# A change to a kernel

A Trainium2 kernel in raw Bass. Each change is traced through the code before it is run; then its result is given, and at the end why.

## The inputs

From the reference program:

~~~python
D_MODEL = 1024
BATCH = 1
SEQ = 256
DEPTH = 1
GRID_W = 64
CTX_LEN = 256
EPS = 1e-6
RET_HEADS = 4
RET_QK_DIM = 128
RET_V_DIM = 256
RET_QK_WIDTH = RET_HEADS * RET_QK_DIM
RET_V_WIDTH = RET_HEADS * RET_V_DIM
RET_CHUNK = 128
ROPE_BASE = 10000.0
HY_WIDTH = 512
HY_SHORT = 3
HY_POS_DIM = 33
HY_BANDS = (HY_POS_DIM - 1) // 2
HY_FFN = 64
HY_DECAY_TARGET = 1e-2
HY_FAST_PCT = 0.3
HY_SLOW_PCT = 1.5
N_GROUPS = 4
EXPERTS_PER_GROUP = 8
N_EXPERTS = N_GROUPS * EXPERTS_PER_GROUP
TOP_K = 2
EXPERT_HIDDEN = 512
MOE_BLOCK = 128
IN_WIDTH = 2 * RET_QK_WIDTH + 2 * RET_V_WIDTH + 3 * HY_WIDTH + 2 * D_MODEL
IN_SPLITS = (RET_QK_WIDTH, 2 * RET_QK_WIDTH, 2 * RET_QK_WIDTH + RET_V_WIDTH, 2 * RET_QK_WIDTH + 2 * RET_V_WIDTH, 2 * RET_QK_WIDTH + 2 * RET_V_WIDTH + 3 * HY_WIDTH, 2 * RET_QK_WIDTH + 2 * RET_V_WIDTH + 3 * HY_WIDTH + D_MODEL)
DEPTH_2 = 2
GROUP_W = D_MODEL // N_GROUPS
HEAD_DIM = 64
N_HEADS = GROUP_W // HEAD_DIM
NA_WIN_ROWS = 8
NA_WIN_COLS = 16
def setup_inputs(seed=0):
    out = dict(first_inputs(seed))
    for name, value in second_inputs(seed + 1).items():
        if name != "x":
            out[name + "_2"] = value
    return out
def setup_inputs(seed=0):
    import zlib
    import numpy as np
    out = dict(_drawn_inputs(seed))
    spreads = {}
    factors = {'norm1_g': 3.118,
     'norm2_g': 2.702,
     'b_in': 4.908,
     'hy_conv_b': 6.227,
     'hy_ffn_b1': 8.0,
     'hy_ffn_freq': 7.681,
     'hy_ffn_b2': 8.0,
     'router_group_b': 8.0,
     'router_expert_b': 7.102,
     'norm1_g_2': 8.0,
     'norm2_g_2': 4.669,
     'na_rpb_2': 59.807,
     'sgu_ln_g_2': 8.0,
     'sgu_ln_b_2': 8.0,
     'sgu_b_2': 8.0,
     'diff_lq1_2': 8.0,
     'diff_lk1_2': 8.0,
     'diff_lq2_2': 8.0,
     'diff_lk2_2': 8.0,
     'diff_subln_g_2': 64.0,
     'final_g_2': 9.064}
    for name, (base, spread) in spreads.items():
        noise = np.random.default_rng([zlib.crc32(name.encode()), seed]).standard_normal(out[name].shape)
        drawn = base * np.exp(spread * noise) if base else spread * noise
        out[name] = jnp.asarray(drawn.astype(out[name].dtype))
    for name, factor in factors.items():
        out[name] = (out[name] * factor).astype(out[name].dtype)
    return out
~~~

## The kernel

This version passes the check below. Parts that the changes do not touch are left out, as marked.

~~~python
from contextlib import ExitStack, contextmanager
import math
import numpy as np
import concourse.bass as bass
from concourse import mybir
F32 = mybir.dt.float32
ALU = mybir.AluOpType
ACT = mybir.ActivationFunctionType
AX_X = mybir.AxisListType.X
P = 128
D = 1024
DT = D // P
T = 256
TT = T // P
# ... lines 15 to 25 left out
GROUPS = 4
PER_GROUP = 8
EXPERTS = GROUPS * PER_GROUP
HIDDEN = 512
HT = HIDDEN // P
CAP = 32
QUAD = 4
QUADS = EXPERTS // QUAD
# ... lines 34 to 48 left out
BASE = [("ident", 128), ("before", 128), ("iota", CAP)]
# ... lines 50 to 61 left out
def build(nc, a, out):
    ctx = ExitStack()
    with ctx:
        def sem(name):
            return ctx.enter_context(nc.semaphore(name))
        def sb(name, shape, scope=ctx):
            return scope.enter_context(nc.sbuf_tensor(name, shape, F32))
        bank = [ctx.enter_context(nc.psum_tensor(f"bank{i}", [P, 512], F32)) for i in range(8)]
# ... lines 70 to 111 left out
        CTX_ATTEND, CTX_OUT = 3 * 4 + 2, 6 * 4 + 2
# ... lines 113 to 211 left out
        def S(name):
            if name not in sems:
                if spare:
                    sems[name] = spare.pop()
                else:
                    sems[name] = sem(f"signal{made[0]}")
                    made[0] += 1
                counts[name] = 0
            return sems[name]
# ... lines 221 to 267 left out
        router_b = sb("router_b", [P, GROUPS + EXPERTS])
        router_g, router_e = conds, cond_pair[:, 0, :, :]
        ident = base[:, 0:P]
        def C0(name, n=None):
            o, w = base_at[name]
            return base[:, o:o + (w if n is None else n)]
# ... lines 274 to 323 left out
        def add_ada_bias(mod, lo, hi, bias):
            return nc.vector.tensor_tensor(mod[:, lo:hi, :], mod[:, lo:hi, :],
                                           bias.rearrange("p (i a) -> p i a", a=1).to_broadcast([P, hi - lo, 2]), ALU.add)
# ... lines 327 to 338 left out
        with ExitStack() as b1:
# ... lines 340 to 362 left out
            with ExitStack() as br:
# ... lines 364 to 367 left out
                with ExitStack() as qkv:
# ... lines 369 to 384 left out
                    PI_B = float(np.float32(np.round((two_pi - PI_A) * 2.0 ** 20) / 2.0 ** 20))
                    PI_C = float(np.float32(two_pi - PI_A - PI_B))
# ... lines 387 to 394 left out
                    for i in range(4):
                        evac.append(("v", lambda e, p, i=i: e.tensor_scalar(
                            kT[:, i, :], p, col("b_in", 4 + i), float(QK) ** -0.5, ALU.add, ALU.mult)))
# ... lines 398 to 455 left out
                    with stage() as block:
# ... lines 457 to 526 left out
                        def _(sp):
# ... lines 528 to 537 left out
                            sp.dma_start(rows[:, 0:QK_W + V_W], a["rows"][:, 0:QK_W + V_W].to_broadcast([P, QK_W + V_W]))\
# ... lines 539 to 542 left out
                        def _(dve):
# ... lines 544 to 571 left out
                            def by_l1(h):
                                dve.wait_ge(S("hy_l1"), h + 1)
                                do(nc.vector.reciprocal(bank[6 + h][:, :], bank[6 + h][:, :]))
# ... lines 575 to 584 left out
                                all_of(dve, *[nc.vector.tensor_scalar(D_of(h), two_tiles(E1("after")), log_g[:, h:h + 1], None,
                                                                      ALU.mult) for h in range(HEADS)])
# ... lines 587 to 607 left out
                            do(nc.vector.reciprocal(rstd[:, xs], rstd[:, xs]))
# ... lines 609 to 629 left out
                            do(nc.vector.reciprocal(rstd[:, cs], rstd[:, cs]))
# ... lines 631 to 650 left out
                        def _(act):
# ... lines 652 to 667 left out
                            act.dma_start(row("decay"), a["rows"][:, QK_W + V_W:].to_broadcast([P, 2 * HEADS]))\
# ... lines 669 to 673 left out
                            act.dma_start(router_b[:, :], a["router_rows"].to_broadcast([P, GROUPS + EXPERTS]))\
# ... lines 675 to 741 left out
                    with stage() as block:
# ... lines 743 to 880 left out
                        def _(dve):
# ... lines 882 to 892 left out
                            def gain_of(mod, sc, g, n):
                                do(stt(out=gain[:, :, n:n + 1], in0=mod[:, sc:sc + 8, n:n + 1], scalar=1.0,
                                       in1=g.rearrange("p (k a) -> p k a", a=1), op0=ALU.add, op1=ALU.mult))
                            for d in range(2):
                                for t in range(TT):
                                    for h in range(HEADS):
                                        nc.vector.tensor_scalar(KD[:, 2 * d + t, h * QK:(h + 1) * QK],
                                                                Kc[:, t, h * QK:(h + 1) * QK],
                                                                k_decay[:, d, h, t:t + 1], float(QK) ** -0.5,
                                                                ALU.mult, ALU.mult).then_inc(S("k_decayed"), 1)
                            bc = lambda r: r.rearrange("p (a t) -> p a t", a=1).to_broadcast([P, 2, T])
# ... lines 904 to 929 left out
                            def read_out(h):
                                r = ret_r[:, h, :]
                                dve.wait_ge(S("ret_root"), h + 1)
                                all_of(dve, nc.vector.reciprocal(r, r))
# ... lines 934 to 975 left out
                            do(nc.vector.reciprocal(rstd[:, cs], rstd[:, cs]))
# ... lines 977 to 1052 left out
        with ExitStack() as b2:
# ... lines 1054 to 1060 left out
            weight = sb("weight", [P, TT, EXPERTS], b2)
            chosen = sb("chosen", [P, TT, EXPERTS], b2)
            over = sb("over", [P, TT, EXPERTS], b2)
            flag = sb("flag", [P, 1], b2)
            flag_i = b2.enter_context(nc.sbuf_tensor("flag_i", [P, 1], mybir.dt.int32))
# ... lines 1066 to 1086 left out
            IN_TILE, OUT_TILE, FF1_TILE, FF2_TILE = 0, 18, 26, 58
# ... lines 1088 to 1092 left out
            yT_c = tmp[:, 0:4, :].rearrange("p a (b t) -> p (a b) t", t=T)
# ... lines 1094 to 1103 left out
            def evacuated_ctx(i):
                if i < OUT_TILE:
                    return K("evac_s"), i + 1
                if i < FF1_TILE:
                    return K("evac_v"), i - OUT_TILE + 1
                if i < FF2_TILE:
                    return K("evac_s"), OUT_TILE + i - FF1_TILE + 1
                return K("evac_v"), DT + i - FF2_TILE + 1
            def ctx_tile(pe, i, products, part=0, parts=1):
                b = i - 2 if i in (2, 3) else i - 4
                if b >= 0 and part == 0:
                    pe.wait_ge(*evacuated_ctx(b))
                for n, (w, x) in enumerate(products):
                    mm = pe.matmul(ctx_bank(i)[:, 0:T], w, x, start=part == n == 0,
                                   stop=part == parts - 1 and n == len(products) - 1)
                if part == parts - 1:
                    mm.then_inc(K("tile"), 1)
                return mm
# ... lines 1122 to 1125 left out
            def ctx_pe(pe, g, i):
# ... lines 1127 to 1130 left out
                if g < CTX_IN + 4:
                    n = 4 * (g + 1) + i
                    if n < OUT_TILE:
# ... lines 1134 to 1139 left out
                        if section in (0, 3, 5, 8):
                            ctx_tile(pe, n, [(hT[:, k, cs][:, m], w[:, k, :]) for k in range(DT)])
                        else:
                            ctx_tile(pe, n, [(w[:, k, m], hT[:, k, cs]) for k in range(DT)])
# ... lines 1144 to 1149 left out
                                mm = pe.matmul(bank[4 + j][:, :], aT_c[:, t, j * P:(j + 1) * P],
                                               C2("token_dft", t * 512, 512), start=t == 0, stop=t == 1)
                            mm.then_inc(K("tdft"), 1)
                    if g == 2 and i == 3:
                        pe.wait_ge(K("spec"), 2)
                        pe.wait_ge(K("evac_s"), 14)
                        for j in range(2):
                            for q in range(2):
                                mm = pe.matmul(bank[4 + j][:, 0:T], C2("channel_dft", q * P, P),
                                               spec_c[:, j, q * T:(q + 1) * T], start=q == 0, stop=q == 1)
                            mm.then_inc(K("cdft"), 1)
                    if g == 3 and i >= 2:
                        n = i - 2
                        pe.wait_ge(K("ln"), 1)
                        pe.wait_ge(K("evac_s"), 16)
                        for s in range(4):
                            o = (s % 2) * HD
                            mm = pe.matmul(bank[6 + n][o:o + HD, (s // 2) * P:(s // 2 + 1) * P],
                                           sv_c[:, n, s * HD:(s + 1) * HD], sgu_w[:, 0, s, :], start=True, stop=True)
                        mm.then_inc(K("sgu"), 1)
                elif 0 <= 4 * g + i - CTX_OUT < DT:
                    n = 4 * g + i - CTX_OUT
                    w = chunk_tile(c, GW)
# ... lines 1173 to 1180 stand in the diff
                    n = 4 * (g - CTX_FF1) + i
                    w = chunk_tile(c, GW)
                    if n == 0:
                        pe.wait_ge(K("h2"), DT)
                    ctx_tile(pe, FF1_TILE + n, [(w[:, k, m], hT[:, k, cs]) for k in range(DT)])
                    if i % 2 == 1:
                        freed[c] = (K("tile"), FF1_TILE + n + 1)
                elif g >= CTX_FF2:
                    n = g - CTX_FF2
                    w = chunk_tile(c, P)
                    if n == 0:
                        pe.wait_ge(K("ff"), 8 * (i + 1))
                    mm = ctx_tile(pe, FF2_TILE + n, [(w[:, 8 * (i % 2) + f, :], ff_c(8 * i + f)) for f in range(8)], i, 4)
                    if i == 1:
                        mm.then_inc(K("ff2_half"), 1)
                        freed[c] = (K("ff2_half"), n + 1)
                    if i == 3:
                        freed[c] = (K("tile"), FF2_TILE + n + 1)
            def ctx_act(act, g, i):
                if g < CTX_IN + 4:
                    n = 4 * (g + 1) + i
                    if n < OUT_TILE:
                        section, j = 2 * (g + 1) + i // 2, i % 2
# ... lines 1204 to 1231 left out
                    if g == 2 and i == 3:
                        for j in range(2):
                            act.wait_ge(K("cdft"), j + 1)
                            nc.scalar.copy(yT_c[:, j, :], bank[4 + j][:, 0:T]).then_inc(K("four"), 1)
# ... lines 1236 to 1243 left out
            def ctx_dve(dve, g, i):
                tt, ts = nc.vector.tensor_tensor, nc.vector.tensor_scalar
                if g == 0 and i == 0:
                    v = row2("lqk").rearrange("p (n w d) -> p n w d", w=2, d=DQ)
                    all_of(dve, tt(lam_tmp[:, :, :], v[:, :, 0, :], v[:, :, 1, :], ALU.mult))
                    nc.vector.tensor_reduce(lam_sum[:, :], lam_tmp[:, :, :], AX_X, ALU.add).then_inc(K("lam_sums"), 1)
                elif g == 0 and i == 2:
                    dve.wait_ge(K("lam_exp"), 1)
                    for l in range(LAYERS):
                        all_of(dve, tt(lam[:, l:l + 1], lam_sum[:, 2 * l + 1:2 * l + 2], lam_sum[:, 2 * l:2 * l + 1],
                                       ALU.subtract))
                        all_of(dve, ts(lam[:, l:l + 1], lam[:, l:l + 1], -lam_init[l], None, ALU.add))
# ... lines 1256 to 1259 left out
                elif g == 2 and i == 0:
                    mean, var = lnst_c[:, :, 0:1], lnst_c[:, :, 1:2]
                    dve.wait_ge(K("evac_s"), 12)
                    all_of(dve, nc.vector.tensor_reduce(mean, sv_c, AX_X, ALU.add))
                    all_of(dve, ts(mean, mean, 1.0 / GW, None, ALU.mult))
                    all_of(dve, tt(sv_c, sv_c, mean.to_broadcast([P, TT, GW]), ALU.subtract))
                    all_of(dve, tt(lnsq_c, sv_c, sv_c, ALU.mult))
                    nc.vector.tensor_reduce(var, lnsq_c, AX_X, ALU.add).then_inc(K("var"), 1)
                elif g == 2 and i == 2:
                    var = lnst_c[:, :, 1:2]
                    over_rows = lambda nm: row2(nm, 0, GW).rearrange("p (a c) -> p a c", a=1).to_broadcast([P, TT, GW])
                    dve.wait_ge(K("std"), 1)
                    all_of(dve, nc.vector.reciprocal(var, var))
                    all_of(dve, tt(sv_c, sv_c, var.to_broadcast([P, TT, GW]), ALU.mult))
                    all_of(dve, tt(sv_c, sv_c, over_rows("ln_g"), ALU.mult))
                    tt(sv_c, sv_c, over_rows("ln_b"), ALU.add).then_inc(K("ln"), 1)
                elif g == 3 and i >= 2:
# ... lines 1277 to 1283 left out
                    tt(yT_c[:, 4:6, n * P:(n + 1) * P], s, su_c[:, :, n * P:(n + 1) * P], ALU.mult)
                elif 0 <= 4 * g + i - CTX_OUT < DT:
                    n = 4 * g + i - CTX_OUT
                    dve.wait_ge(K("tile"), OUT_TILE + n + 1)
                    nc.vector.scalar_tensor_tensor(out=cT[:, n, :], in0=ctx_bank(OUT_TILE + n)[:, 0:T],
# ... lines 1289 to 1300 left out
            def attend_pe(pe, s):
                if s < UNITS:
                    kind, h, t = unit(s)
                    if s == 0:
                        pe.wait_ge(*evacuated_ctx(OUT_TILE - 1))
                    if s >= 2:
                        pe.wait_ge(K("exp"), 2 * (s - 1))
                    if s == 1:
                        pe.wait_ge(S("moe_added"), DT)
                    for m in range(2):
                        if kind == "na":
                            r, j, q, k = slice(m * HD, (m + 1) * HD), h, naq_c, nak
                        else:
                            o = (h % 2) * HD + m * DQ
                            r, j, q, k = slice(o, o + DQ), h // 2, dfq_c, dfk
                        pe.matmul(score_bank(s, m), q[r, j, t * P:(t + 1) * P], k[r, j, cs],
                                  start=True, stop=True).then_inc(K("score"), 1)
                if s - 3 in PAIR_END:
                    pair = PAIR_END.index(s - 3)
                    v = nav if pair < 2 else dfv
                    pe.wait_ge(K("pt"), s - 2)
                    if pair >= 1:
                        pe.wait_ge(K("y"), pair)
                    for j in range(2):
                        for m in range(2):
                            o = (2 * (pair % 2) + m) * HD
                            mm = pe.matmul(bank[7][m * HD:(m + 1) * HD, (pair % 2) * T:(pair % 2 + 1) * T],
                                           v[:, 2 + j, o:o + HD], probT[:, m, j, :], start=j == 0, stop=j == 1)
                    mm.then_inc(K("o"), 1)
                if 2 <= s < UNITS + 2:
                    u = s - 2
                    kind = unit(u)[0]
                    pe.wait_ge(K("p"), u + 1)
                    if u == 0:
                        pe.wait_ge(K("sgu_out"), 2)
                    else:
                        pe.wait_ge(K("pt"), u)
                    for m in range(2 if kind == "na" else 1):
                        for j in range(2):
                            mm = pe.transpose(bank[6][:, (2 * m + j) * P:(2 * m + j + 1) * P],
                                              prob[u % 2][:, m, j * P:(j + 1) * P], ident)
                    mm.then_inc(K("turn"), 1)
            def attend_dve(dve, s):
                if s < UNITS:
                    for m in range(2):
                        dve.wait_ge(K("score"), 2 * s + m + 1)
                        nc.vector.tensor_reduce(stat[:, s % 2, 0, m:m + 1], score_bank(s, m),
                                                AX_X, ALU.min).then_inc(K("max"), 1)
                if 1 <= s <= UNITS:
# ... lines 1350 to 1352 left out
                    all_of(dve, nc.vector.reciprocal(r, stat[:, u % 2, 1, :]))
# ... lines 1354 to 1359 left out
                                                            ALU.mult, ALU.mult))
                        nc.vector.scalar_tensor_tensor(out=p[:, 0, :], in0=p[:, 0, :], scalar=r[:, 0:1], in1=p[:, 1, :],
                                                       op0=ALU.mult, op1=ALU.add).then_inc(K("p"), 1)
            def attend_act(act, s):
                if s < UNITS:
                    if s >= 2:
                        act.wait_ge(K("turn"), s - 1)
                    for m in range(2):
                        act.wait_ge(K("max"), 2 * s + m + 1)
                        nc.scalar.activation(prob[s % 2][:, m, :], score_bank(s, m), ACT.Exp,
                                             scale=-1.0, bias=stat[:, s % 2, 0, m:m + 1],
                                             accum_out=stat[:, s % 2, 1, m:m + 1]).then_inc(K("exp"), 1)
                if s - 3 in PAIR_END:
                    pair = PAIR_END.index(s - 3)
                    act.wait_ge(K("o"), pair + 1)
                    nc.scalar.copy(yT_c[:, (2, 3, 6, 7)[pair], :], bank[7][:, (pair % 2) * T:(pair % 2 + 1) * T])\
                        .then_inc(K("y"), 1)
                if 2 <= s < UNITS + 2:
                    kind, h, t = unit(s - 2)
                    act.wait_ge(K("turn"), s - 1)
                    if kind == "na":
                        nc.scalar.copy(probT[:, :, :, t * P:(t + 1) * P],
                                       bank[6][:, :].rearrange("p (m j i) -> p m j i", m=2, i=P)).then_inc(K("pt"), 1)
# ... lines 1383 to 1392 stand in the diff
                if g == CTX_FF1 - 1 and n == 1:
                    pe.wait_ge(K("n2_sq"), DT)
                    for k in range(DT):
                        mm = pe.matmul(bank[6][:, 0:T], ones[:, :], sq_c[:, k, :], start=k == 0, stop=k == DT - 1)
                    mm.then_inc(K("n2_sum"), 1)
            def ctx_act_beside(act, g, n):
                if 0 <= 4 * g + n - CTX_ATTEND < 8:
                    for s in range(2 * (4 * g + n - CTX_ATTEND), 2 * (4 * g + n - CTX_ATTEND) + 2):
                        attend_act(act, s)
                if g == 5 and n == 2:
                    act.wait_ge(K("y"), 4)
                    nc.scalar.activation(dsq_c.rearrange("p (j t) -> p j t", j=2), yT_c[:, 6:8, :], ACT.Square)\
                        .then_inc(K("dsq"), 1)
                if g == 6 and n == 0:
                    act.wait_ge(K("dsum"), 1)
                    nc.scalar.activation(dsq_c, bank[4][:, :], ACT.Sqrt, bias=eps[:, 0:1]).then_inc(K("droot"), 1)
                if g == CTX_FF1 - 1 and n == 1:
                    act.wait_ge(K("n2_sum"), 1)
                    nc.scalar.activation(rstd[:, cs], bank[6][:, 0:T], ACT.Sqrt, bias=eps[:, 0:1], scale=1.0 / D)\
                        .then_inc(K("n2_root"), 1)
                if g == CTX_FF1 - 1 and n == 2:
                    for k in range(DT):
                        act.wait_ge(K("n2_unit"), k + 1)
                        nc.scalar.activation(hT[:, k, cs], hT[:, k, cs], ACT.Identity, bias=mods[1][:, 24 + k, 1:2])\
                            .then_inc(K("h2"), 1)
            def ctx_dve_beside(dve, g, n):
                if 0 <= 4 * g + n - CTX_ATTEND < 8:
                    for s in range(2 * (4 * g + n - CTX_ATTEND), 2 * (4 * g + n - CTX_ATTEND) + 2):
                        if s != UNITS:
                            attend_dve(dve, s)
                if g == 6 and n == 0:
                    all_of(dve, nc.vector.tensor_scalar(gl_c[:, :], col("subln", 0), 1.0 - lam_init[0], None, ALU.mult))
                    dve.wait_ge(K("droot"), 1)
                    all_of(dve, nc.vector.reciprocal(dsq_c, dsq_c))
                    y = yT_c[:, 6:8, :]
# ... lines 1428 to 1430 left out
                if g == CTX_FF1 - 1 and n == 1:
# ... lines 1432 to 1435 left out
                    all_of(dve, nc.vector.reciprocal(rstd[:, cs], rstd[:, cs]))
# ... lines 1437 to 1440 left out
            NS = QUAD * CAP
            with ExitStack() as s:
                h_tok = sb("h_tok", [P, TT, D], s)
                pick = sb("pick", [P, TT, EXPERTS * CAP], s)
# ... lines 1445 to 1455 left out
                L = scratch(0, TT, GROUPS + EXPERTS)
                small = scratch(72, TT, 16)
                wide4 = [scratch(104 + 8 * i, TT, GROUPS) for i in range(3)]
                wide32 = [scratch(128 + 64 * i, TT, EXPERTS) for i in range(4)]
                rank = scratch(384, TT, EXPERTS)
                picked_w = tmp[:, 0:4, :].rearrange("p (t a) c -> p t (a c)", t=TT)
                logits = tmp[0:GROUPS + EXPERTS, 4, 0:T]
                squares = h_tok[:, :, :].rearrange("p t (a c) -> p (t a) c", c=T)
                weighted = pick[:, 0, 0:T]
                eps_squared, root_ready, gain_n3 = slots[:, 0:1], slots[:, 1:2], slots[:, 8:16]
                tail = Modulations([(at["ada2_tail"][0], mods[2][:, 0:4, :], 1)], bank[2:3], bank[3:4], [pick[:, 1, 0:T]],
# ... lines 1467 to 1475 left out
                def if_over(eng):
                    eng.wait_ge(S("flag_ready"), 1)
                    return eng.If(eng.value_load(flag_i[0:1, 0:1], min_val=0, max_val=1) > 0)
                ada = Modulations([(c, mods[1][:, 36 + 4 * n:40 + 4 * n, :], 1) for n, c in enumerate(at["ada2_router"][1:4])],
                                  bank[2:4], bank[4:6], [tmp[:, 0, :], tmp[:, 1, :]], ident)
                tok_bank = [bank[3], bank[2], bank[0], bank[1]]
                logits_t = bank[7][:, 0:TT * (GROUPS + EXPERTS)].rearrange("p (t n) -> p t n", t=TT)
                def four(b):
                    return b[:, :].rearrange("p (k c) -> p k c", k=4)
                def pieces_after(i):
                    return {1: (0, 1), 3: (2, 3)}.get(i, ())
                with stage() as block:
                    @block.tensor
                    def _(pe):
                        def gather(q):
                            if q >= 2:
                                pe.wait_ge(S("moe_added"), DT * (q - 1))
                            if q == 2:
                                pe.wait_ge(K("exp"), 2 * UNITS)
                            for k in range(DT):
                                for t in range(TT):
                                    mm = pe.matmul(side[k // 4][:, (k % 4) * NS:(k % 4 + 1) * NS],
                                                   h_tok[:, t, k * P:(k + 1) * P], pick[:, t, q * NS:(q + 1) * NS],
                                                   start=t == 0, stop=t == TT - 1)
                                if k % 4 == 3:
# ... lines 1501 to 1506 stand in the diff
                                for x in range(QUAD):
                                    mm = pe.matmul(up[m][x * CAP:(x + 1) * CAP, :],
                                                   rowsT[:, 2 * n + k, x * CAP:(x + 1) * CAP], w[:, x, :],
                                                   start=n == k == 0, stop=n == 3 and k == 1)
                                mm.then_inc(S("moe_up"), 1)
                                freed[c] = (S("moe_up"), 16 * q + 8 * m + 2 * n + k + 1)
                        def turn(q):
                            pe.wait_ge(S("moe_hid"), q + 1)
                            for h in range(HT):
                                mm = pe.transpose(up[0][:, h * NS:(h + 1) * NS], hid[:, h * P:(h + 1) * P], ident)
# ... lines 1517 to 1522 stand in the diff
                                for x in range(QUAD):
                                    mm = pe.matmul(up[1 - half_d][x * CAP:(x + 1) * CAP, :], hidT[:, h, x * CAP:(x + 1) * CAP],
                                                   w[:, x, :], start=h == 0, stop=h == HT - 1)
                                mm.then_inc(S("moe_down"), 1)
                                freed[c] = (S("moe_down"), 8 * q + 2 * h + half_d + 1)
                        def scatter(q, half_d):
                            if half_d == 0:
                                pe.wait_ge(S("moe_y"), 2 * q + 2)
                                pe.wait_ge(S("moe_rows"), 2 * min(q + 1, QUADS - 1) + 2)
                            for k in range(4 * half_d, 4 * half_d + 4):
                                if k >= 4 and k % 2 == 0:
                                    pe.wait_ge(S("moe_added"), DT * q + k - 2)
                                mm = pe.matmul(side[(k // 2) % 2][:, (k % 2) * T:(k % 2 + 1) * T], yb[:, k * P:(k + 1) * P],
                                               spread[:, q, :], start=True, stop=True)
                                if k % 2 == 1:
                                    mm.then_inc(S("moe_scatter"), 1)
                        ada.pe(pe, 0)
                        ada.pe(pe, 1)
                        ada.pe(pe, 2, turns=False)
                        ada.turn(pe, 1)
                        for k in range(DT):
                            pe.wait_ge(S("h"), k + 1)
                            pe.matmul(bank[0][0:EXPERTS, 0:T], router_e[:, k, :], hT[:, k, xs], start=k == 0, stop=k == DT - 1)
                            mm = pe.matmul(bank[0][EXPERTS:EXPERTS + GROUPS, 0:T], router_g[:, k, :], hT[:, k, xs],
                                           start=k == 0, stop=k == DT - 1)
                        mm.then_inc(S("logits"), 1)
                        for n in range(4):
                            t, h = divmod(n, 2)
                            if n < 2:
                                pe.wait_ge(S("ada_part"), 2 + n)
                            if n == 2:
                                pe.wait_ge(S("logits_out"), 1)
                                for i in range(TT):
                                    mm = pe.transpose(logits_t[:, i, :], logits[:, i * P:(i + 1) * P], ident[0:36, 0:36])
                                mm.then_inc(S("logits_turned"), 1)
                            for j in range(4):
                                mm = pe.transpose(tok_bank[n][:, j * P:(j + 1) * P], hT[:, 4 * h + j, t * P:(t + 1) * P], ident)
                            mm.then_inc(S("tok_turned"), 1)
                        ada.turn(pe, 2)
                        ctx_pe(pe, -1, 0)
                        pe.wait_ge(S("logits_read"), TT)
                        ctx_pe(pe, -1, 1)
                        pe.wait_ge(S("tok_out"), 4)
                        pe.wait_ge(S("ada_added"), 3)
                        pe.wait_ge(S("chosen"), 1)
                        pe.matmul(bank[4][:, 0:32], C0("before"), chosen[:, 0, :], start=True, stop=True)
                        pe.matmul(bank[4][:, 32:64], ones[:, :], chosen[:, 0, :], start=True, stop=False)
                        pe.matmul(bank[4][:, 32:64], C0("before"), chosen[:, 1, :], start=False, stop=True)
                        pe.matmul(bank[4][:, 64:96], ones[:, :], chosen[:, 0, :], start=True, stop=False)
# ... lines 1572 to 1580 stand in the diff
                            for j in range(2):
                                for t in range(TT):
                                    mm = pe.transpose(bank[4 + n % 2][:, j * T + t * P:j * T + (t + 1) * P],
                                                      picked_w[:, t, (2 * n + j) * NS:(2 * n + j + 1) * NS], ident)
                            mm.then_inc(S("spread_turned"), 1)
                        with pe.If(flagged > 0):
                            pe.wait_ge(S("spread_out"), QUADS // 2)
                            pe.wait_ge(S("over_dve"), 1)
                            for b in range(4):
                                mm = pe.matmul(bank[b][:, :], zeros[:, 0:P], zeros[:, :], start=True, stop=True,
                                               skip_group_check=True)
                            mm.then_inc(S("over_pe"), 1)
                            with pe.Fori(0, EXPERTS) as e:
                                pe.wait_ge(S("over_dve"), e * OVER + 2)
                                for t in range(TT):
                                    mm = pe.matmul(bank[4][:, t * P:(t + 1) * P], wcol[:, t, :], ident, start=True, stop=True)
                                mm.then_inc(S("over_pe"), 1)
                                with pe.Fori(0, HT) as h:
                                    pe.wait_ge(S("over_loaded"), (e * HT + h) * 48 + 48)
                                    pe.wait_ge(S("over_dve"), e * OVER + h * 2 + 2)
                                    for m in range(2):
                                        for k in range(DT):
                                            mm = pe.matmul(bank[5][:, m * T:(m + 1) * T], w13[:, m, k * P:(k + 1) * P],
# ... lines 1604 to 1610 left out
                            pe.wait_ge(S("over_dve"), EXPERTS * OVER + 1 + DT)
# ... lines 1612 to 1672 left out
                    def _(sp):
                        sp.dma_start(rows2[:, :], a["rows2"].to_broadcast([P, n_rows2])).then_inc(K("tables"), 16)
                        sp.dma_start(c2[:, :], a["const2"]).then_inc(K("tables"), 16)
                        for h in range(2):
                            sp.dma_start(sgu_b[h * HD:(h + 1) * HD, :, :, :],
                                         a["sgu_b"][h:h + 1].to_broadcast([HD, LAYERS, 2, P])).then_inc(K("tables"), 16)
# ... lines 1679 to 1681 left out
                    def _(act):
# ... lines 1683 to 1694 left out
                        nc.scalar.copy(logits, bank[0][0:GROUPS + EXPERTS, 0:T]).then_inc(S("logits_out"), 1)
# ... lines 1696 to 1702 left out
                        do(nc.scalar.activation(small[:, :, 6:7], small[:, :, 5:6], ACT.Exp), "gap_exp")
# ... lines 1704 to 1770 left out
                    def _(dve):
# ... lines 1772 to 1774 left out
                        def add(q, half_d):
                            for k in range(4 * half_d, 4 * half_d + 4):
# ... lines 1777 to 1782 left out
                        tt, ts = nc.vector.tensor_tensor, nc.vector.tensor_scalar
                        sc = lambda i: small[:, :, i:i + 1]
                        w4 = lambda x: x.to_broadcast([P, TT, GROUPS])
                        w32 = lambda x: x.to_broadcast([P, TT, EXPERTS])
                        iota = lambda n: C0("iota", n).rearrange("p (a e) -> p a e", a=1).to_broadcast([P, TT, n])
                        reduce = nc.vector.tensor_reduce
                        def first_where_max(x, best, first, hot, hot2, n, wn):
                            do(reduce(best, x, AX_X, ALU.max))
                            do(tt(hot, x, wn(best), ALU.is_equal))
                            do(ts(hot, hot, -100.0, 100.0, ALU.mult, ALU.add))
                            do(tt(hot2, hot, iota(n), ALU.add))
                            do(reduce(first, hot2, AX_X, ALU.min))
                            do(tt(hot, hot2, wn(first), ALU.is_equal))
                        do(nc.vector.reciprocal(rstd[:, xs], rstd[:, xs]))
                        for k in range(DT):
                            nc.vector.scalar_tensor_tensor(out=hT[:, k, xs], in0=xT[:, k, :], scalar=gain[:, k, 0:1],
                                                           in1=rstd[:, xs], op0=ALU.mult, op1=ALU.mult)\
                                .then_inc(S("n2_unit"), 1)
                        ada.dve(dve, 1)
                        dve.wait_ge(S("logits_turned"), 1)
                        for t in range(TT):
                            do(tt(L[:, t, :], logits_t[:, t, :], router_b[:, :], ALU.add), "logits_read")
                        g = L[:, :, EXPERTS:EXPERTS + GROUPS]
                        first_where_max(g, sc(0), sc(1), wide4[1], wide4[2], GROUPS, w4)
                        do(tt(wide4[0], g, w4(sc(0)), ALU.subtract), "group_shifted")
                        one1, one2, E, U = wide32
                        for t in range(TT):
                            do(nc.vector.tensor_copy(U[:, t, :].rearrange("p (g e) -> p g e", g=GROUPS),
                                                     wide4[1][:, t, :].rearrange("p (g a) -> p g a", a=1)
                                                     .to_broadcast([P, GROUPS, PER_GROUP])))
                        do(tt(E, L[:, :, 0:EXPERTS], U, ALU.mult))
                        do(ts(U, U, 1e30, -1e30, ALU.mult, ALU.add))
                        do(tt(E, E, U, ALU.add))
                        first_where_max(E, sc(3), sc(1), one1, U, EXPERTS, w32)
                        do(ts(U, one1, -2e30, None, ALU.mult))
                        do(tt(E, E, U, ALU.add))
                        first_where_max(E, sc(4), sc(1), one2, U, EXPERTS, w32)
                        do(tt(chosen[:, :, :], one1, one2, ALU.add), "chosen")
                        do(tt(sc(5), sc(4), sc(3), ALU.subtract), "top_gap")
                        ada.dve(dve, 2)
# ... lines 1823 to 1828 stand in the diff
                        do(ts(rank, rank, -1.0, None, ALU.add))
                        per_e = lambda x: x.rearrange("p (e a) -> p e a", a=1).to_broadcast([P, EXPERTS, CAP])
# ... lines 1831 to 1854 stand in the diff
                        dve.wait_ge(K("tables"), 80)
                        with if_over(dve):
                            dve.wait_ge(S("spread_turned"), QUADS // 2)
                            nc.vector.memset(zeros, 0.0).then_inc(S("over_dve"), 1)
                            with dve.Fori(0, EXPERTS) as e:
                                nc.vector.tensor_copy(wcol, over[:, :, bass.ds(e, 1)].to_broadcast([P, TT, P]))\
                                    .then_inc(S("over_dve"), 1)
                                with dve.Fori(0, HT) as h:
                                    dve.wait_ge(S("over_act"), (e * HT + h) * 2 + 2)
                                    nc.vector.tensor_tensor(over_hid, silu, bank[5][:, T:2 * T], ALU.mult)\
                                        .then_inc(S("over_dve"), 1)
                                    dve.wait_ge(S("over_dve"), e * OVER + h * 2 + 3)
                                    nc.vector.tensor_tensor(over_hid, over_hid, wrow, ALU.mult).then_inc(S("over_dve"), 1)
                            dve.wait_ge(S("over_pe"), EXPERTS * OVER + 1)
                            for i in range(DT):
                                nc.vector.scalar_tensor_tensor(out=xT[:, i, :],
                                                               in0=bank[i // 2][:, (i % 2) * T:(i % 2 + 1) * T],
                                                               scalar=mods[0][:, 40 + i, 0:1], in1=xT[:, i, :],
                                                               op0=ALU.mult, op1=ALU.add).then_inc(S("over_dve"), 1)
                            dve.wait_ge(S("over_dve"), EXPERTS * OVER + 1 + DT)
                        rows(0)
                        for q in range(QUADS + 1):
                            if q == QUADS:
# ... lines 1878 to 1881 left out
                                do(ts(gain_n3, gain_n3, EPS, None, ALU.add), "small_gains")
# ... lines 1883 to 1887 left out
                            for i in range(4):
# ... lines 1889 to 1891 left out
                                if q == QUADS and i < 2:
                                    for k in range(4 * i, 4 * i + 4):
                                        dve.wait_ge(S("x_sq"), k + 1)
                                        name = "x_weighted" if k == DT - 1 else "dve_order"
                                        if k == 0:
                                            do(ts(weighted, squares[:, k, :], gain_n3[:, 0:1], None, ALU.mult), name)
# ... lines 1898 to 1906 left out
                                if q == QUADS and i == 2:
                                    dve.wait_ge(S("x_root"), 1)
                                    do(nc.vector.reciprocal(rstd[:, xs], rstd[:, xs]))
# ... lines 1910 to 1925 left out
                            for i in range(4):
                                ctx_dve(dve, 3 * q + 2, i)
                                if i == 1 and 3 * q + 2 == (CTX_ATTEND + UNITS // 2) // 4:
# ... lines 1929 to 1986 left out
            with stage() as block:
# ... lines 1988 to 2328 left out
                def _(dve):
                    tt, ts = nc.vector.tensor_tensor, nc.vector.tensor_scalar
                    stt = nc.vector.scalar_tensor_tensor
                    column = lambda x: x.rearrange("p (k a) -> p k a", a=1)
                    def gain_of(mod, sc, g, which=0):
                        all_of(dve, stt(out=gain[:, :, which:which + 1], in0=mod[:, sc:sc + 8, which:which + 1], scalar=1.0,
# ... lines 2335 to 2339 left out
                    def rope(l):
                        over_pair = lambda r: r.rearrange("p (a t) -> p a t", a=1).to_broadcast([P, 2, T])
# ... lines 2342 to 2347 left out
                    def attend(l, s):
                        if s < UNITS:
                            kind, h, t = unit(s)
                            for m in range(2):
# ... lines 2352 to 2357 left out
                                nc.vector.tensor_reduce(stat_x[:, s % 2, 0, m:m + 1], att_bank(s, m)[:, :], AX_X, ALU.min)\
                                    .then_inc(S("max"), 1)
                        if 1 <= s <= UNITS:
# ... lines 2361 to 2363 left out
                            all_of(dve, nc.vector.reciprocal(r, stat_x[:, u % 2, 1, :]))
                            if unit(u)[0] == "na":
                                for m in range(2):
                                    i = ts(p[:, m, :], p[:, m, :], r[:, m:m + 1], None, ALU.mult)
                                i.then_inc(S("p"), 1)
                            else:
                                all_of(dve, ts(p[:, 1, :], p[:, 1, :], r[:, 1:2], lam[:, l:l + 1], ALU.mult, ALU.mult))
                                stt(out=p[:, 0, :], in0=p[:, 0, :], scalar=r[:, 0:1], in1=p[:, 1, :],
                                    op0=ALU.mult, op1=ALU.add).then_inc(S("p"), 1)
                    def centred(l):
                        mean, var = lnst[:, :, 0:1], lnst[:, :, 1:2]
                        dve.wait_ge(S("gelu"), 2 * l + 1)
                        all_of(dve, nc.vector.tensor_reduce(mean, sv, AX_X, ALU.add))
                        all_of(dve, ts(mean, mean, 1.0 / GW, None, ALU.mult))
                        all_of(dve, tt(sv, sv, mean.to_broadcast([P, TT, GW]), ALU.subtract))
                        all_of(dve, tt(lnsq, sv, sv, ALU.mult))
                        nc.vector.tensor_reduce(var, lnsq, AX_X, ALU.add).then_inc(S("var"), 1)
                    def normed(l):
                        var = lnst[:, :, 1:2]
                        over_rows = lambda nm: row2(nm, l * GW, GW).rearrange("p (a c) -> p a c", a=1).to_broadcast([P, TT, GW])
                        dve.wait_ge(S("std"), l + 1)
                        all_of(dve, nc.vector.reciprocal(var, var))
                        all_of(dve, tt(sv, sv, var.to_broadcast([P, TT, GW]), ALU.mult))
# ... lines 2387 to 2397 left out
                    def windowed(l):
                        dve.wait_ge(S("biases_loaded"), 256 * (l + 1))
                        for n in range(2 * HEADS):
                            v = biases[:, n, :].rearrange("p (i c) -> p i c", c=GRID_W)
                            tt(v, v, C2("window").rearrange("p (a c) -> p a c", a=1).to_broadcast([P, 4, GRID_W]), ALU.add)\
# ... lines 2403 to 2412 left out
                    for l in range(LAYERS):
                        all_of(dve, ts(gl[:, l:l + 1], col("subln", l), 1.0 - lam_init[l], None, ALU.mult))
                    all_of(dve, nc.vector.reciprocal(rstd[:, cs], rstd[:, cs]))
# ... lines 2416 to 2419 left out
                    for l in range(LAYERS):
# ... lines 2421 to 2438 left out
                        for j in range(2):
                            all_of(dve, nc.vector.reciprocal(dsq[:, j, :], dsq[:, j, :]))
# ... lines 2441 to 2450 left out
                        all_of(dve, nc.vector.reciprocal(rstd[:, xs], rstd[:, xs]))
# ... lines 2452 to 2463 left out
                        for n in range(FT):
# ... lines 2465 to 2479 left out
                            if l == 0 and n == 9:
# ... lines 2481 to 2484 left out
                                all_of(dve, nc.vector.reciprocal(rstd[:, cs], rstd[:, cs]))
# ... lines 2486 to 2494 left out
                        if l == 0:
                            gain_of(mods[2], 8, col("norm1_g_2", 8, 8))
                            dve.wait_ge(S("root"), 2)
                            all_of(dve, nc.vector.reciprocal(rstd[:, xs], rstd[:, xs]))
                            scaled()
                    dve.wait_ge(S("root"), 2 * LAYERS)
                    all_of(dve, nc.vector.reciprocal(rstd[:, xs], rstd[:, xs]))
# ... lines 2502 to 2504 left out
def constants():
# ... lines 2506 to 2529 left out
    base = {"ident": ident, "before": (p[:, None] < p[None, :]), "iota": np.broadcast_to(np.arange(1.0 * CAP), (P, CAP))}
# ... lines 2531 to 2621 left out
~~~

## The check

Each version is built for the chip and then run in the instruction-level simulator with its race detector on. The run must end, and the outputs must be finite and agree with the reference within bounds. A version can fail by a data race, a semaphore race, a deadlock, NaN or inf, wrong values, a read of memory that it has not written, or a refusal by the build. The simulator fills memory that was never written with NaN and refuses most reads of bytes that still belong to an earlier tile.

## Change 1, to the kernel above

~~~diff
--- before.py
+++ after.py
@@ -1173,8 +1173,11 @@
                     if n == 0:
                         pe.wait_ge(K("four"), 2)
                         pe.wait_ge(K("y"), 4)
+                        ctx_tile(pe, OUT_TILE, [(w[:, k, m], yT_c[:, k, :]) for k in range(6)], 0, 2)
                         pe.wait_ge(K("post"), 1)
-                    ctx_tile(pe, OUT_TILE + n, [(w[:, k, m], yT_c[:, k, :]) for k in range(DT)])
+                        ctx_tile(pe, OUT_TILE, [(w[:, k, m], yT_c[:, k, :]) for k in (6, 7)], 1, 2)
+                    else:
+                        ctx_tile(pe, OUT_TILE + n, [(w[:, k, m], yT_c[:, k, :]) for k in range(DT)])
                     if i % 2 == 1:
                         freed[c] = (K("tile"), OUT_TILE + n + 1)
                 elif CTX_FF1 <= g < CTX_FF2:
@@ -1383,10 +1386,12 @@
                     else:
                         nc.scalar.copy(probT[:, h % 2, :, t * P:(t + 1) * P],
                                        bank[6][:, 0:2 * P].rearrange("p (j i) -> p j i", i=P)).then_inc(K("pt"), 1)
+            def ctx_pe_between(pe, g, n):
+                if 0 <= 4 * g + n - CTX_ATTEND < 8:
+                    attend_pe(pe, 2 * (4 * g + n - CTX_ATTEND))
             def ctx_pe_beside(pe, g, n):
                 if 0 <= 4 * g + n - CTX_ATTEND < 8:
-                    for s in range(2 * (4 * g + n - CTX_ATTEND), 2 * (4 * g + n - CTX_ATTEND) + 2):
-                        attend_pe(pe, s)
+                    attend_pe(pe, 2 * (4 * g + n - CTX_ATTEND) + 1)
                 if g == 5 and n == 3:
                     pe.wait_ge(K("dsq"), 1)
                     pe.matmul(bank[4][:, :], C2("head_mean"), dsq_c, start=True, stop=True).then_inc(K("dsum"), 1)
@@ -1501,6 +1506,8 @@
                                     mm.then_inc(S("moe_gather"), 1)
                         def up_piece(q, m, n):
                             for k in range(2):
+                                if k == 1:
+                                    ctx_pe_between(pe, 3 * q + m, n)
                                 c = expert_chunk[q, m, n, k]
                                 wait_chunk(pe, c)
                                 w = chunk_tile(c, HIDDEN)
@@ -1517,6 +1524,8 @@
                             mm.then_inc(S("moe_turn"), 1)
                         def down_piece(q, h):
                             for half_d in range(2):
+                                if half_d == 1:
+                                    ctx_pe_between(pe, 3 * q + 2, h)
                                 c = expert_chunk[q, 2, h, half_d]
                                 wait_chunk(pe, c)
                                 w = chunk_tile(c, D // 2)
@@ -1572,9 +1581,10 @@
                         pe.matmul(bank[4][:, 64:96], ones[:, :], chosen[:, 1, :], start=False, stop=True)\
                             .then_inc(S("ranked"), 1)
                         ctx_pe(pe, -1, 2)
-                        pe.wait_ge(S("flag_ready"), 1)
-                        flagged = pe.value_load(flag_i[0:1, 0:1], min_val=0, max_val=1)
                         for n in range(QUADS // 2):
+                            if n == 2:
+                                pe.wait_ge(S("flag_ready"), 1)
+                                flagged = pe.value_load(flag_i[0:1, 0:1], min_val=0, max_val=1)
                             pe.wait_ge(S("picked"), n // 2 + 1)
                             if n >= 2:
                                 pe.wait_ge(S("spread_out"), n - 1)
@@ -1823,6 +1833,14 @@
                         dve.wait_ge(S("group_exp"), 1)
                         do(reduce(sc(2), wide4[2], AX_X, ALU.add))
                         do(nc.vector.reciprocal(sc(2), sc(2)))
+                        dve.wait_ge(S("gap_exp"), 1)
+                        do(ts(sc(7), sc(6), 1.0, None, ALU.add))
+                        do(nc.vector.reciprocal(sc(7), sc(7)))
+                        do(tt(sc(7), sc(7), sc(2), ALU.mult))
+                        do(tt(sc(8), sc(7), sc(6), ALU.mult))
+                        do(tt(one1, one1, w32(sc(7)), ALU.mult))
+                        do(tt(one2, one2, w32(sc(8)), ALU.mult))
+                        do(tt(weight[:, :, :], one1, one2, ALU.add))
                         dve.wait_ge(S("ranked"), 1)
                         do(nc.vector.scalar_tensor_tensor(out=rank, in0=bank[4][:, 0:64].rearrange("p (t e) -> p t e", t=TT),
                                                           scalar=1.0, in1=chosen[:, :, :], op0=ALU.add, op1=ALU.mult))
@@ -1831,24 +1849,17 @@
                         row_no = C0("iota").rearrange("p (a c) -> p a c", a=1).to_broadcast([P, EXPERTS, CAP])
                         for t in range(TT):
                             do(tt(pick[:, t, :].rearrange("p (e c) -> p e c", c=CAP), row_no, per_e(rank[:, t, :]), ALU.is_equal))
-                        dve.wait_ge(S("gap_exp"), 1)
-                        do(ts(sc(7), sc(6), 1.0, None, ALU.add))
-                        do(nc.vector.reciprocal(sc(7), sc(7)))
-                        do(tt(sc(7), sc(7), sc(2), ALU.mult))
-                        do(tt(sc(8), sc(7), sc(6), ALU.mult))
-                        do(tt(one1, one1, w32(sc(7)), ALU.mult))
-                        do(tt(one2, one2, w32(sc(8)), ALU.mult))
-                        do(tt(weight[:, :, :], one1, one2, ALU.add))
-                        do(ts(over[:, :, :], rank, float(CAP), None, ALU.is_ge))
-                        do(nc.vector.tensor_reduce(flag[:, :], bank[4][:, 64:96], AX_X, ALU.max))
-                        do(ts(flag[:, :], flag[:, :], float(CAP), None, ALU.is_gt))
-                        do(nc.vector.tensor_copy(flag_i[:, :], flag[:, :]), "flag_ready")
                         for h in range(2):
                             for t in range(TT):
                                 e = slice(h * EXPERTS // 2, (h + 1) * EXPERTS // 2)
                                 part = lambda x: x[:, t, :].rearrange("p (e c) -> p e c", c=CAP)[:, e, :]
                                 i = tt(part(picked_w), part(pick), per_e(weight[:, t, :])[:, e, :], ALU.mult)
                             i.then_inc(S("picked"), 1)
+                            if h == 0:
+                                do(ts(over[:, :, :], rank, float(CAP), None, ALU.is_ge))
+                                do(nc.vector.tensor_reduce(flag[:, :], bank[4][:, 64:96], AX_X, ALU.max))
+                                do(ts(flag[:, :], flag[:, :], float(CAP), None, ALU.is_gt))
+                                do(nc.vector.tensor_copy(flag_i[:, :], flag[:, :]), "flag_ready")
                         do(tt(over[:, :, :], over[:, :, :], weight[:, :, :], ALU.mult))
                         dve.wait_ge(S("ada_added"), 3)
                         do(add_ada_bias(mods[1], 16, 48, col("ada_b_2", 16, 32)))
~~~

### Trace

1. The diff, hunk by hunk.
 - `ctx_pe`, out-projection branch: tile `OUT_TILE` (18) is split, with k 0..5 before `K("post")` and k 6, 7 after. It touches `ctx_bank(18)`, `yT_c` and `K("tile")`.
 - `ctx_pe_between` is new: it runs `attend_pe` for even s, and `ctx_pe_beside` keeps odd s. It touches the score banks, banks 6 and 7, and `K("score")`, `K("turn")`, `K("o")`.
 - `up_piece` and `down_piece` call it between the two halves of a piece.
 - PE: the `flag_ready` wait and `value_load` move into the spread loop at n == 2.
 - DVE: the weight computation moves before the `ranked` wait, and the flag computation moves between the two `picked` halves.

2. First hunk. `ctx_tile(pe, OUT_TILE, ..., 0, 2)` has `part=0`, so `b = 18 - 4 = 14` and it waits `evacuated_ctx(14)`, which is `K("evac_s")` at 15. In the matmul, `start=part == n == 0` is a chain meaning part == n and n == 0, so start is true only at n = 0 of part 0. For part 1, `part == n == 0` gives 1 == 0 at n = 0 and 1 == 1 == 0 at n = 1, both false. `stop` needs part 1 and n = 1 of a two-item list, so it is true at k = 7 only. `mm.then_inc(K("tile"), 1)` fires once, in part 1. The count is unchanged.

3. Is anything else put in that bank between the parts? Between them stands only `pe.wait_ge(K("post"), 1)`, so no other `first_mm` can clear the bits. The Trainium skill's PSUM page says a second `first_mm` in the same bank and quadrant would clear the open group's bits; none is issued here. Part 0 reads `yT_c` rows 0..5. Rows 0, 1 come from `K("four")`, 2 waited. Rows 2, 3, 6, 7 come from the copies `(2, 3, 6, 7)[pair]`, covered by `K("y")` 4. Rows 4, 5 come from DVE's `tt(yT_c[:, 4:6, ...])` at g == 3, whose increment is in left-out lines or absent.

4. Who orders rows 4, 5 before part 0? Previously `K("post")` came from DVE at g == 6, n == 0, later in DVE's stream. The printed write `tt(yT_c[:, 4:6, n * P:(n + 1) * P], s, su_c..., ALU.mult)` carries no `then_inc`. So it increments nothing, and PE can learn of it only through later DVE increments. PE's waits now are `four` (ACT), `y` 4 (ACT), and `evac_s` 15. `K("sgu_out")` 2, waited in `attend_pe` at u == 0, comes from left-out lines in that DVE branch (1277 to 1283), before the final multiply; it frees banks 6 and 7, the `sgu` product banks.

5. Does a later DVE increment that PE has seen cover it? In `attend_dve`, DVE later increments `K("max")` and `K("p")`; PE waits `K("p")` up to u = 15 and `K("exp")`, which ACT reaches after `K("max")`. `CTX_ATTEND` is 3*4+2 = 14, so attention runs at 4g+n from 14 to 21, starting at g = 3, n = 2. The multiply is at g == 3, i >= 2, the same window. At g = 3 the multiplies are on DVE; attention continues to s = 15, and the last `p` increments come after them in DVE's stream. Is completion in order on DVE? The PSUM page calls the VectorE queue strict FIFO, and the VectorE page says the next op, if it is held, does not start until the pipe empties. It adds that this drain is no data-visibility fence for a same-engine read after write, measured only for consecutive ops.

6. Would the race detector accept FIFO order across that distance? The baseline shows the same pattern in printed lines. In `attend_dve` the `na` loop and `gain_of` use explicit fences, but `mm.then_inc` on PE and the final `i.then_inc(S("p"), 1)` for a loop of `m` attach one increment to the last of several instructions, as does `i.then_inc(S("picked"), 1)` after two `t` writes that PE then transposes. So increments by a later instruction are relied on to cover an earlier one's write. `all_of(dve, ...)` calls after it also wait on DVE's own work. Rows 4, 5 are therefore covered by `y` 4: ACT's `y` follows `o`, which follows `pt` and `p`, all from later DVE instructions. That closes the suspicion.

7. What did `K("post")` protect in part 1? The subln post step writes `y = yT_c[:, 6:8, :]`, in place at g == 6, n == 0. Part 0 avoids rows 6, 7; part 1 reads them after the wait. Part 0 reads nothing the step writes. `CTX_OUT` is 26, so n = 0 is g = 6, i = 2.

8. Bank use at part 0: at g = 6, n = 0, ACT reads bank 4 for `droot`. `ctx_bank` is in left-out lines. Tiles may use banks 4..7, and the earlier version waited for `post`, which follows `droot`, before touching `ctx_bank(18)`. Could part 0 write the bank that holds `dsum`? `ctx_tile` uses `i - 4` reuse, apart from `i in (2, 3)`, so four banks cycle. `ctx_pe` writes `bank[4 + j]` and `bank[6 + n]` for side products while tiles up to 17 use `ctx_bank`, with no wait tying those to the tile's evacuation beyond `evac_s`. Tile 18 has 18 % 4 = 2.

9. Which bank could that be? Bank 4 holds `dsum`, and `attend_pe` uses 6, 7 and `score_bank`. `attend_pe` at s == 0 waits `evacuated_ctx(OUT_TILE - 1)`, so score banks overlap the tile banks. The `i in (2, 3)` case, waiting on tiles 0 and 1, means tiles 0..3 use two banks, 4.. four banks. Tiles 0 and 1 issue while 4, 5 are the router's, so tiles 0..3 sit in 6, 7. Then 4, 5 cycle in from tile 4 with period four: tile 6 reuses tile 2's bank. But both b = 0 and b = 2 sharing a bank contradicts four banks unless the mapping shifts; with i = 4, 5 in banks 4, 5 and 6, 7 in 6, 7, tile 18 (18 % 4 = 2) falls in bank 6. By that reading tile 18 is bank 6, not bank 4, and `turn` results there were read by ACT before `y` 4.

10. Second hunk and calls. In `up_piece(q, m, n)`, `ctx_pe_between(pe, 3 * q + m, n)` runs even s between k = 0 and k = 1. `down_piece` uses `3 * q + 2, h`. Together with `ctx_pe_beside` each s is issued once, in order: 0, 1, 2 to 15. At s = 1, `pe.wait_ge(S("moe_added"), DT)` is met by DVE at q = 0's add. First s = 0 is at g = 3, n = 2, q = 1, m = 0. It is earlier than before relative to `ctx_pe(pe, 3, 2)`, which issues sgu matmuls at g == 3, i >= 2.

11. Is there a cycle or overwrite there? s = 2 at g = 3, n = 3 transposes u = 0 into bank 6 after waiting `K("sgu_out")` 2. The second sgu product, n = 1, is issued by PE in `ctx_pe(pe, 3, 3)`. If the main loop issues `ctx_pe(g, i)` after `up_piece`, then s = 2, now inside `up_piece(1, 0, 3)`, waits for `sgu_out` 2 before PE issues the sgu that produces it. The `sgu_out` count of 2 needs both n, and `mm.then_inc(K("sgu"), 1)` is i = 3's. The PE main loop is in left-out lines 1612 to 1672; whether `ctx_pe` precedes the piece is not printed.

12. What do DVE's printed lines suggest? DVE runs `ctx_dve(dve, 3 * q + 2, i)` then, inside the i loop, the beside step. The names "between" and "beside" place the latter after the piece with `ctx_pe`. Tile accounting helps: `freed[c]` and `expert_chunk` order do not fix it. In the old order, either `ctx_pe` ran before `beside` in both cases. If the piece comes first, PE blocks at `sgu_out` 2 while the second sgu is unissued: a hang. If `ctx_pe` comes first, it closes. Also s = 0 waits `evac_s` for tile 17, issued at g = 3, i = 1: fine either way.

13. PE flag move. `QUADS // 2` is 4, so n = 2 occurs and `flagged` is set before `pe.If`. n = 0, 1 wait `picked` 1; `flag_ready` comes after `picked` 1 and before `picked` 2. Formerly the flag wait also ensured bank 4's `[64:96]` read by DVE was finished before PE wrote `bank[4 + n % 2]` at n = 0. Now `picked` 1 precedes `do(nc.vector.tensor_reduce(flag[:, :], bank[4][:, 64:96], AX_X, ALU.max))`.

14. Does anything stop PE at n = 0? It waits `picked` at 1 only. Then it transposes into `bank[4][:, 0:512]`, columns 0..511, including 64:96, while DVE, after incrementing `picked`, runs `over` and then reads `bank[4][:, 64:96]`. No `spread_out` wait applies for n < 2. Write against read on the same bytes, unordered. The PSUM page warns that a TensorE write with a VectorE read on one bank and quadrant is a collision with wrong data.

15. DVE weight move: `sc(2)`, `one1`, `one2` are ready, `gap_exp` comes from ACT after `top_gap`, already incremented. `rank` is separate scratch (384 to 448). No cycle with `ranked`, which needs only `chosen`.

16. Forecast: the bank 4 overlap is certain in the printed code; the possible `sgu_out` hang rests on unseen order. The `flag` reduce should be reported as racing with the first spread transpose.

Verdict before the run: it fails with a data race (chance of passing: 6 in 100).

### Result

The version failed with a data race.

~~~text
PsumBankConflict: PSUM bank conflict (core 0): DVE READ(bank4) and the earlier PE WRITE(bank4) both use PSUM bank 4, partitions 0-31, and nothing orders them: the earlier instruction is PE instruction #1574 and engine DVE is only synchronized with PE instructions through #1562.
Prior Instruction I-2991 :  PE Matmult out=[dt.float32@bank4_set+384:[[512, 128], [1, 128]]] in=[dt.float32@base_set:[[288, 128], [1, 128]], dt.float32@tmp_set+1152:[[4096, 128], [1, 128]]] start_tensor_calc=True stop_tensor_calc=True is_transpose=True tile_size=(128, 128) tile_position=(0, 0)  update:S[signal39]++1
Current Instruction I-6452 : DVE TensorReduce wait:S[dve_order]>=152 out=[dt.float32@flag_set:[[1, 128], [1, 1]]] in=[dt.float32@bank4_set+64:[[512, 128], [1, 32]]] op=AluOpType.max axis=AxisListType.X  update:S[dve_order]++1
~~~

## Trying a fix

Steps 13 and 14 found this fault. PE #1574, reported as I-2991, transposes into `bank4_set+384` once `picked` reaches 1. DVE's TensorReduce I-6452 still reads `bank4_set+64`. A repair must place that read before the first `picked` increment; the remaining flag work can stay.

~~~diff
--- before.py
+++ after.py
@@ -1850,4 +1850,5 @@
                         for t in range(TT):
                             do(tt(pick[:, t, :].rearrange("p (e c) -> p e c", c=CAP), row_no, per_e(rank[:, t, :]), ALU.is_equal))
+                        do(nc.vector.tensor_reduce(flag[:, :], bank[4][:, 64:96], AX_X, ALU.max))
                         for h in range(2):
                             for t in range(TT):
@@ -1858,5 +1859,4 @@
                             if h == 0:
                                 do(ts(over[:, :, :], rank, float(CAP), None, ALU.is_ge))
-                                do(nc.vector.tensor_reduce(flag[:, :], bank[4][:, 64:96], AX_X, ALU.max))
                                 do(ts(flag[:, :], flag[:, :], float(CAP), None, ALU.is_gt))
                                 do(nc.vector.tensor_copy(flag_i[:, :], flag[:, :]), "flag_ready")
~~~

The reduce is DVE's last printed read of the ranking results in bank 4, and `picked` 1 now follows it, so the first spread transpose is ordered after it. The number of `dve_order` increments stays the same. What remains is the possible wait of PE at s = 2 on `sgu_out` 2, whose order against `ctx_pe` is not printed, and the later read of `rank`, whose storage is likely apart from `picked_w`. Chance of passing: 77 in 100.

The patched version passed the check.

The run confirms that the reduce ahead of `picked` ends the conflict, and that neither the suspected wait on `sgu_out` nor the later read of `rank` fails in the simulator; the patched version was not run on a chip. The storage of `rank` was a guess at left-out lines. The patch cures the fault and gives up the overlap of that reduce with the first transposes. The try's "must" is too strong: restoring PE's early `flag_ready` wait would also order them, but takes that hunk back.

## Why change 1 failed

The deciding rule is that two engines' accesses to one PSUM bank within the same 32-partition quadrant must be ordered, whichever columns they touch; here both span all 128 partitions. The Trainium skill's PSUM page says that a TensorE write and a VectorE read on one bank and quadrant at once raise `PSUM_COLLISION` and mostly return wrong data. Before the change, the `flag_ready` wait stood ahead of every spread transpose. On a chip the read would be at risk of that whenever the two overlap (not run).

The trace in hindsight. Steps 13 and 14 decided it, with the true cause. Step 5 is false: "PE waits `K("p")` up to u = 15"; that wait stands under `2 <= s < UNITS + 2` and u = s - 2, so u is at most `UNITS - 1`, 11. Step 6 says the "`na` loop" uses "explicit fences"; the printed one in `attend` has only `i.then_inc(S("p"), 1)`, and that of `attend_dve` is left out. Its "all from later DVE instructions" fits only `p`: `pt` is incremented by ACT's copy and `o` by a PE matmul, though both follow `p`. Step 15's "which needs only `chosen`" is false: PE also waits for `tok_out` 4 and `ada_added` 3, among others, before the matmuls that raise `ranked`. Steps 8 and 9 guessed the map of `ctx_bank`; steps 11 and 12 rested on the left-out order of `ctx_pe` and the pieces. The patched version keeps the split tile and `ctx_pe_between` and passed, so the simulator found neither a bank fault there nor the suspected `sgu_out` hang.

To carry over. When a wait is moved later, list every access it ordered besides the value it names: here `flag_ready` also held PE off a PSUM bank until DVE's last read of it, and `picked` came before that read.
